# A change to a kernel

A Trainium2 kernel in Tile. Each change is traced through the code before it is run; then its result is given, and at the end why.

## The inputs

From the reference program:

~~~python
D_MODEL = 1024
BATCH = 1
SEQ = 512
DEPTH = 2
CHUNK = 64
Q_BLOCK = 128
N_MIXERS = 2
N_RET_LAYERS = (DEPTH + 1) // 2
N_DIFF_LAYERS = DEPTH // 2
MIX_WIDTH = D_MODEL
MEM_LEN = 256
MEM_HEADS = 4
MEM_HEAD_DIM = 64
MEM_WIDTH = MEM_HEADS * MEM_HEAD_DIM
MAIN_WIDTH = MIX_WIDTH - MEM_WIDTH
RET_HEADS = 6
RET_V_DIM = MAIN_WIDTH // RET_HEADS
RET_QK_DIM = RET_V_DIM // 2
DIFF_HEADS = 6
DIFF_HEAD_DIM = MAIN_WIDTH // (2 * DIFF_HEADS)
DIFF_V_DIM = 2 * DIFF_HEAD_DIM
IN_WIDTH = 3 * MAIN_WIDTH + MEM_WIDTH
FFN_DIM = -(-8 * D_MODEL // (3 * 256)) * 256
EPS = 1e-6
kernel_name = 'hybrid_retention_diffattn_block'
_drawn_inputs = setup_inputs
def setup_inputs(seed: int = 0) -> dict:
    key = jax.random.key(seed)
    ks = jax.random.split(key, 24)
    n = jax.random.normal
    f = jnp.float32
    def gain(k, shape):
        return 1.0 + 0.02 * n(k, shape, f)
    return {
        'x': n(ks[0], (BATCH, SEQ, D_MODEL), f),
        'mem': n(ks[1], (BATCH, MEM_LEN, D_MODEL), f),
        'attn_norm_w': gain(ks[2], (DEPTH, D_MODEL)),
        'w_in': n(ks[3], (DEPTH, D_MODEL, IN_WIDTH), f) * D_MODEL ** -0.5,
        'w_out': n(ks[4], (DEPTH, MIX_WIDTH, D_MODEL), f) * MIX_WIDTH ** -0.5,
        'mem_norm_w': gain(ks[5], (D_MODEL,)),
        'w_mem_kv': n(ks[6], (DEPTH, D_MODEL, 2 * MEM_WIDTH), f) * D_MODEL ** -0.5,
        'mem_q_norm_w': gain(ks[7], (DEPTH, MEM_HEAD_DIM)),
        'mem_k_norm_w': gain(ks[8], (DEPTH, MEM_HEAD_DIM)),
        'ret_gn_w': gain(ks[9], (N_RET_LAYERS, RET_HEADS, RET_V_DIM)),
        'diff_q_norm_w': gain(ks[10], (N_DIFF_LAYERS, DIFF_HEAD_DIM)),
        'diff_k_norm_w': gain(ks[11], (N_DIFF_LAYERS, DIFF_HEAD_DIM)),
        'diff_lambda_q1': 0.1 * n(ks[12], (N_DIFF_LAYERS, DIFF_HEAD_DIM), f),
        'diff_lambda_k1': 0.1 * n(ks[13], (N_DIFF_LAYERS, DIFF_HEAD_DIM), f),
        'diff_lambda_q2': 0.1 * n(ks[14], (N_DIFF_LAYERS, DIFF_HEAD_DIM), f),
        'diff_lambda_k2': 0.1 * n(ks[15], (N_DIFF_LAYERS, DIFF_HEAD_DIM), f),
        'diff_subln_w': gain(ks[16], (N_DIFF_LAYERS, DIFF_V_DIM)),
        'ffn_norm_w': gain(ks[17], (DEPTH, D_MODEL)),
        'w_gate_up': n(ks[18], (DEPTH, D_MODEL, 2 * FFN_DIM), f) * D_MODEL ** -0.5,
        'w_down': n(ks[19], (DEPTH, FFN_DIM, D_MODEL), f) * FFN_DIM ** -0.5,
    }
def setup_inputs(seed=0):
    import zlib
    import numpy as np
    out = dict(_drawn_inputs(seed))
    spreads = {}
    factors = {'mem_norm_w': 8.0,
     'mem_q_norm_w': 8.0,
     'mem_k_norm_w': 8.0,
     'ret_gn_w': 4.634,
     'diff_q_norm_w': 5.833,
     'diff_k_norm_w': 6.27,
     'diff_lambda_q2': 200.0,
     'diff_subln_w': 109.597,
     'ffn_norm_w': 2.803,
     'diff_lambda_q1': 2.959}
    for name, (base, spread) in spreads.items():
        noise = np.random.default_rng([zlib.crc32(name.encode()), seed]).standard_normal(out[name].shape)
        drawn = base * np.exp(spread * noise) if base else spread * noise
        out[name] = __import__('jax').numpy.asarray(drawn.astype(out[name].dtype))
    for name, factor in factors.items():
        out[name] = (out[name] * factor).astype(out[name].dtype)
    return out
~~~

## The kernel

This version passes the check below. Parts that the changes do not touch are left out, as marked.

~~~python
import heapq
import math
from contextlib import ExitStack
import numpy as np
import concourse.bass as bass
import concourse.tile as tile
from concourse import mybir
from concourse._compat import with_exitstack
from concourse.masks import make_identity
F32 = mybir.dt.float32
F32R = mybir.dt.float32r
AF = mybir.ActivationFunctionType
ALU = mybir.AluOpType
AX = mybir.AxisListType
P = 128
D = 1024
T = 512
M = 256
KT = D // P
TT = T // P
DEPTH = 2
H = 6
HM = 4
DH = 64
MAIN = 768
FFN = 2816
NF = FFN // P
EPS = 1e-6
LAM_INIT = 0.8 - 0.6 * math.exp(-0.3)
SUBS = ((0, 8), (8, 16), (16, 22))
CW = 1024
C_ATT, C_FFN, C_MEM = 0, 16, 32
C_MQ, C_MK, C_GN, C_DQ, C_DK, C_SUB, C_LAM = 40, 42, 44, 50, 51, 52, 53
NPAR = C_LAM + 4 * DH
def in_blocks(layer):
    r = lambda a, n: list(range(a, a + n))
    if layer == 0:
        out = [("v1", r(1280, 256) + r(2304, 256)), ("v0", r(768, 512))]
        for p in range(3):
            out += [(f"q{p}", r(p * P, P)), (f"k{p}", r(384 + p * P, P))]
        out += [(f"g{h}", r(1536 + h * P, P)) for h in range(H)]
    else:
        q0, q1, q2 = [(f"qk{p}", r(p * 256, 256) + r(768 + p * 256, 256)) for p in range(3)]
        v0, v1, qc = ("v0", r(1536, 512)), ("v1", r(2048, 256)), ("qc", r(2304, 256))
        out = [q0, v0, qc, q1, q2, v1]
    return out
KV_AT = (2, 0)
def chunk_specs():
    specs = []
    r = lambda a, n: list(range(a, a + n))
    for l in range(DEPTH):
        for j, (name, cols) in enumerate(in_blocks(l)):
            if j == KV_AT[l]:
                for i in range(4):
                    specs.append((("kv", l, i), "w_mem_kv", l, i * 256, 2, r(0, 512)))
            n = len(cols) // P
            for i in range(n):
                specs.append((("in", l, name, i), "w_in", l, i * (D // n), KT // n, cols))
        for d in range(KT):
            specs.append((("out", l, d), "w_out", l, 0, KT, r(d * P, P)))
        for s, (f0, f1) in enumerate(SUBS):
            for f in range(f0, f1):
                for u in range(2):
                    specs.append((("gu", l, f, u), "w_gate_up", l, 0, KT, r(u * FFN + f * P, P)))
            for d in range(KT):
                specs.append((("down", l, s, d), "w_down", l, f0 * P, f1 - f0, r(d * P, P)))
    return specs
SPECS = chunk_specs()
INDEX = {s[0]: i for i, s in enumerate(SPECS)}
DELAY = {("pe", "act"): 0.20, ("pe", "dve"): 0.20, ("act", "pe"): 0.23, ("act", "dve"): 0.14,
         ("act", "pool"): 0.17, ("dve", "pe"): 0.20, ("dve", "act"): 0.13, ("dve", "pool"): 0.16,
         ("pool", "pe"): 0.20, ("pool", "dve"): 0.06, ("pool", "act"): 0.08}
EARLY = 0.3
def region(ap):
    step = ap.ap[0][0]
    lo = ap.offset % step
    return ap.tensor.name, lo, lo + 1 + sum(s * (n - 1) for s, n in ap.ap[1:])
def free_size(ap):
    n = 1
    for d in ap.shape[1:]:
        n *= d
    return n
class Weave:
    def __init__(self):
        self.n, self.q = 0, []
        self.clock = {"pe": 0.0, "dve": 0.0, "act": 0.0, "pool": 0.0, "dma": 0.0}
        self.written = {}
        self.floor = self.last = self.cur = 0.0
    @property
    def t(self):
        return self.clock["pe"]
    def add(self, gen, delay=0.0):
        heapq.heappush(self.q, (self.t + delay, self.n, gen))
        self.n += 1
    def run(self, engine, us, outs, ins):
        start = max(self.clock[engine], self.floor)
        for ap in ins + outs:
            name, lo, hi = region(ap)
            for a, b, end, by in self.written.get(name, ()):
                if a < hi and lo < b and by != engine:
                    start = max(start, end + DELAY.get((by, engine), 0.0))
        end = self.clock[engine] = start + us
        for ap in outs:
            name, lo, hi = region(ap)
            w = [z for z in self.written.get(name, ()) if z[0] < lo or z[1] > hi]
            self.written[name] = w + [(lo, hi, end, engine)]
        self.last = end
        self.cur = max(self.cur, end + 0.2)
    def backlog(self):
        return max(self.clock["dve"], self.clock["act"]) - self.t
    def step(self):
        due, _, gen = heapq.heappop(self.q)
        self.clock["pe"] = max(self.t, due - EARLY)
        self.cur = 0.0
        try:
            delay = next(gen)
        except StopIteration:
            return
        due = max(self.t, self.cur) if delay is None else self.t + delay
        heapq.heappush(self.q, (due, self.n, gen))
        self.n += 1
    def pump(self):
        while self.q and self.q[0][0] <= self.t + EARLY:
            self.step()
    def until(self, cond):
        for _ in range(100000):
            if cond():
                return
            self.step()
        raise RuntimeError("the side streams wait for each other")
class Engine:
    def __init__(self, weave, name, engine):
        self.weave, self.name, self.engine = weave, name, engine
    def __getattr__(self, op):
        call = getattr(self.engine, op)
        def go(out, *args, **kw):
            named = [v for k, v in kw.items() if isinstance(v, bass.AP) and k != "accum_out"]
            ins = [v for v in args if isinstance(v, bass.AP)] + named
            outs = [out] + [v for k, v in kw.items() if k == "accum_out"]
            n = free_size(ins[0] if op == "tensor_reduce" else out)
            if self.name == "pe":
                us = max(0.107, n * 0.000417) * (1 if ins[0].dtype == F32R or op == "transpose" else 4)
            elif self.name == "act":
                us = 0.09 + 0.00084 * n + 0.19 * ("accum_out" in kw)
            elif self.name == "pool":
                us = 0.3 + 0.165 * n if kw.get("op") == ALU.pow else 0.17 + 0.0021 * n
            elif self.name == "dma":
                us = n * P * 4 / 360e3
            else:
                us = 0.07 + 0.00104 * n + 0.06 * any(free_size(v) == 1 and n > 1 for v in ins[1:])
            self.weave.run(self.name, us, outs, ins)
            return call(out, *args, **kw)
        return go
@with_exitstack
def body(ctx: ExitStack, tc: tile.TileContext, x_d, mem_d, w_d, par_d, dec_d, ali_d, out_d):
    nc = tc.nc
    const = ctx.enter_context(tc.tile_pool(name="const", bufs=1))
    sb = ctx.enter_context(tc.tile_pool(name="sb", bufs=1))
    ps = ctx.enter_context(tc.tile_pool(name="ps", bufs=1, space=bass.MemoryType.PSUM))
    W = Weave()
    V, A, G = Engine(W, "dve", nc.vector), Engine(W, "act", nc.scalar), Engine(W, "pool", nc.gpsimd)
    TE, DMA = Engine(W, "pe", nc.tensor), Engine(W, "dma", nc.sync)
    uid = [0]
    def nm(s):
        uid[0] += 1
        return f"{s}_{uid[0]}"
    def page(tag, shape, bufs, dt=F32):
        return sb.tile(shape, dt, tag=tag, name=nm(tag), bufs=bufs)
    CAP = {"wk": 12, "qk": 16, "zo": 6, "tab": 3, "ps": 8, "acc": 4, "o": 2}
    free = dict(CAP)
    banks = [0.0] * CAP["ps"]
    def need(tag, n, also=None):
        W.until(lambda: free[tag] >= n and (also is None or free[also] >= n))
        for z in (tag, also) if also else (tag,):
            free[z] -= n
    def take(**tags):
        while any(free[tag] < n for tag, n in tags.items()):
            yield 0.5
        for tag, n in tags.items():
            free[tag] -= n
    def give(tag, n):
        free[tag] += n
        if tag == "ps":
            for _ in range(n):
                heapq.heappush(banks, W.last)
    def wk(shape, dt=F32):
        return page("wk", shape, CAP["wk"] + 1, dt)
    def qk(shape, dt=F32R):
        return page("qk", shape, CAP["qk"], dt)
    def zo(shape, dt=F32):
        return page("zo", shape, CAP["zo"], dt)
    def tab(shape):
        return page("tab", shape, 3)
    def small(n):
        return page("sm", [P, n], 24)
    def bank():
        b = ps.tile([P, 512], F32, tag="ps", name=nm("ps"), bufs=CAP["ps"])
        W.written[region(b[:, :])[0]] = [(0, 512, heapq.heappop(banks), "dve")]
        return b
    def acc():
        need("ps", 1, "acc")
        return bank()
    def f(ap):
        return ap.bitcast(F32)
    ident = const.tile([P, P], F32, name="ident")
    make_identity(nc, ident)
    ones = const.tile([P, P], F32, name="ones")
    nc.vector.memset(ones, 1.0)
    mhalf = const.tile([P, 16], F32, name="mhalf")
    nc.vector.memset(mhalf, -0.5)
    mvH = const.tile([P, 2, HM, P], F32R, name="mvH")
    mvL = const.tile([P, 2, HM, P], F32R, name="mvL")
    nc.gpsimd.memset(f(mvH), 0.0)
    nc.gpsimd.memset(f(mvL), 0.0)
    mkH = const.tile([P, 2, M], F32R, name="mkH")
    mkL = const.tile([P, 2, M], F32R, name="mkL")
    xT = [const.tile([P, T], F32, name=f"xT{k}") for k in range(KT)]
    par = const.tile([P, NPAR], F32, name="par")
    der = const.tile([P, 8], F32, name="der")
    def col(c):
        return par[:, c:c + 1]
    def mm3(out, a, b, start, stop):
        (aH, aL), (bH, bL) = a, b
        TE.matmul(out, lhsT=aH, rhs=bH, start=start, stop=False)
        TE.matmul(out, lhsT=aH, rhs=bL, start=False, stop=False)
        TE.matmul(out, lhsT=aL, rhs=bH, start=False, stop=stop)
    def transpose(out, src):
        TE.transpose(out, src, ident)
    def split_h(dH, src, scale=None):
        if scale is None:
            A.activation(dH, src, AF.Copy)
        else:
            A.activation(dH, src, AF.Copy, scale=scale)
    def split_l(dH, dL, src, scale=None):
        if scale is None:
            V.tensor_tensor(dL, src, f(dH), op=ALU.subtract)
        else:
            V.scalar_tensor_tensor(dL, src, scale, f(dH), op0=ALU.mult, op1=ALU.subtract)
    def split(dH, dL, src, scale=None):
        split_h(dH, src, scale)
        split_l(dH, dL, src, scale)
    def split_later(*parts):
        for dH, _, *src in parts:
            split_h(dH, *src)
        yield
        for p in parts:
            split_l(*p)
    def power(dst, src, n):
        G.tensor_tensor(dst, src, mhalf[:, :n], op=ALU.pow)
    loaded, staged = {}, {}
    def stage_load(i):
        if i in loaded or i >= len(SPECS):
            return
        n = SPECS[i][4] * len(SPECS[i][5])
        raw = page("wr", [P, CW], 3)
        parts = 2 if i < 4 else 1
        cuts = [slice(j * n // parts, (j + 1) * n // parts) for j in range(parts)]
        for s in cuts:
            DMA.dma_start(raw[:, s], w_d[i][:, s])
        loaded[i] = raw, cuts, n
    def stage(i):
        if i in staged or i >= len(SPECS):
            return
        stage_load(i)
        raw, cuts, n = loaded[i]
        W.floor = W.t
        wH = page("wh", [P, CW], 3, F32R)
        wL = page("wl", [P, CW], 3, F32R)
        for s in cuts:
            split_h(wH[:, s], raw[:, s])
            if SPECS[i][0][0] == "in" and SPECS[i][0][1] == 1:
                G.tensor_tensor(wL[:, s], raw[:, s], f(wH[:, s]), op=ALU.subtract)
            else:
                split_l(wH[:, s], wL[:, s], raw[:, s])
        W.floor = 0.0
        staged[i] = [t[:, :n].rearrange("p (k n) -> p k n", k=SPECS[i][4]) for t in (wH, wL)]
    def chunk(*key):
        i = INDEX[key]
        for j in range(3 if i > 3 else 1):
            stage(i + j)
        return staged.pop(i)
    def xw_page():
        return page("xw", [P, T], 2 * KT, F32R)
    def add_square(sq_sum, s, first):
        if first:
            A.activation(sq_sum, s, AF.Square)
        else:
            sq = tab([P, T])[:, :sq_sum.shape[1]]
            A.activation(sq, s, AF.Square)
            G.tensor_tensor(sq_sum, sq_sum, sq, op=ALU.add)
    def sum_squares(srcs, ntok):
        sq_sum = tab([P, T])[:, :ntok]
        for k, s in enumerate(srcs):
            add_square(sq_sum, s, k == 0)
        return sq_sum
    class Norm:
        pass
    def token_norm(srcs, ntok, out, bc=False, sq_sum=None):
        n = ntok // P
        if sq_sum is None:
            sq_sum = sum_squares(srcs, ntok)
        yield
        yield from take(ps=1)
        pr = bank()
        for t in range(n):
            TE.matmul(pr[:, t:t + 1], lhsT=sq_sum[:, t * P:(t + 1) * P], rhs=ones[:, 0:1], start=True, stop=True)
        m, e, r = [page("r", [P, TT], 8)[:, :n] for _ in range(3)]
        V.tensor_scalar(m, pr[:, :n], 1.0 / D, EPS, op0=ALU.mult, op1=ALU.add)
        V.tensor_scalar(e, m, EPS, None, op0=ALU.mult)
        power(r, m, n)
        give("ps", 1)
        out.m, out.em, out.r = m, e, r
        if bc:
            yield from take(wk=1)
            diag = wk([P, T])
            for t in range(TT):
                V.tensor_scalar(diag[:, t * P:(t + 1) * P], ident, r[:, t:t + 1], None, op0=ALU.mult)
            yield
            give("wk", 1)
            yield from take(ps=1)
            pb = bank()
            TE.matmul(pb, lhsT=ones, rhs=diag, start=True, stop=True)
            out.bc = tab([P, T])
            A.activation(out.bc, pb, AF.Copy)
            give("ps", 1)
    def norm_x(c, bc=False):
        xw = []
        for k in range(KT):
            h_, l_ = xw_page(), xw_page()
            split(h_, l_, xT[k], scale=col(c + k))
            xw.append((h_, l_))
        nrm = Norm()
        W.add(token_norm(xT, T, nrm, bc))
        W.pump()
        return xw, nrm
    def first_norm(c, nrm):
        xw, sq_sum = [], tab([P, T])
        def before(i):
            for k in (2 * i, 2 * i + 1):
                h_, l_ = xw_page(), xw_page()
                split(h_, l_, xT[k], scale=col(c + k))
                xw.append((h_, l_))
            for k in (2 * i, 2 * i + 1):
                add_square(sq_sum, xT[k], k == 0)
            if i == 3:
                W.add(token_norm(None, T, nrm, sq_sum=sq_sum))
        return xw, before
    def tok_block(layer, name, xw, evac, before=lambda i: None):
        accs = []
        for i in range(4):
            before(i)
            wH, wL = chunk("in", layer, name, i)
            for t in range(TT):
                ts = slice(t * P, (t + 1) * P)
                if i == 0:
                    accs.append(acc())
                for kk in range(2):
                    k = 2 * i + kk
                    mm3(accs[t], (xw[k][0][:, ts], xw[k][1][:, ts]), (wH[:, kk, :], wL[:, kk, :]), k == 0, k == KT - 1)
                if i == 3:
                    evac(t, accs[t])
                W.pump()
    def tok_block_half(layer, name, xw, evac):
        ws = [chunk("in", layer, name, i) for i in range(2)]
        for t in range(TT):
            a = acc()
            ts = slice(t * P, (t + 1) * P)
            for k in range(KT):
                w = ws[k // 4]
                mm3(a[:, :256], (xw[k][0][:, ts], xw[k][1][:, ts]), (w[0][:, k % 4, :], w[1][:, k % 4, :]), k == 0, k == KT - 1)
                if k == KT - 1:
                    evac(t, a[:, :256])
                if k % 4 == 3:
                    W.pump()
    def feat_tile(a, w, acts, first=True, last=True):
        for i, (k, act) in enumerate(acts):
            mm3(a, (w[0][:, k, :], w[1][:, k, :]), act, first and i == 0, last and i == len(acts) - 1)
            W.pump()
    def group_norm(src, em, groups, dst):
        n = groups * DH
        sq = wk([P, n])
        A.activation(sq, src, AF.Square)
        ms = small(groups)
        V.tensor_reduce(ms, sq.rearrange("p (g d) -> p g d", d=DH), axis=AX.X, op=ALU.add)
        mt, q = small(groups), small(groups)
        V.tensor_scalar(mt, ms, 1.0 / DH, em, op0=ALU.mult, op1=ALU.add)
        power(q, mt, groups)
        yield
        V.tensor_tensor(dst.rearrange("p (g d) -> p g d", d=DH), src.rearrange("p (g d) -> p g d", d=DH),
                                q.unsqueeze(2).to_broadcast([P, groups, DH]), op=ALU.mult)
    def head_norm(z, po, em):
        sq = wk([P, TT, P])
        A.activation(sq, po.rearrange("p (t e) -> p t e", t=TT), AF.Square)
        ms, mt, q = small(TT), small(TT), small(TT)
        V.tensor_reduce(ms, sq, axis=AX.X, op=ALU.add)
        V.scalar_tensor_tensor(mt, ms, 1.0 / P, em, op0=ALU.mult, op1=ALU.add)
        power(q, mt, TT)
        yield
        V.tensor_tensor(z, po.rearrange("p (t e) -> p t e", t=TT), q.unsqueeze(2).to_broadcast([P, TT, P]), op=ALU.mult)
    def mem_load(layer):
        if layer == 0:
            free["qk"] -= 8
            hs, ls = [[qk([P, 2, M]) for _ in range(4)] for _ in range(2)]
        else:
            hs, ls = [[page("v", [P, 3, M], 8, F32R) for _ in range(3)] for _ in range(2)]
        raws = [zo([P, 2, M]) for _ in range(4)]
        n = 2 if layer == 0 else 3
        wm = [(hs[k // n][:, k % n, :], ls[k // n][:, k % n, :]) for k in range(KT)]
        srcs = [raws[k // 2][:, k % 2, :] for k in range(KT)]
        def load(kp):
            DMA.dma_start(raws[kp], mem_d[kp])
        def prepare(kp):
            for k in (2 * kp, 2 * kp + 1):
                split(*wm[k], srcs[k], scale=col(C_MEM + k))
        return wm, srcs, load, prepare
    def mem_kv(layer, mem, before=lambda i: None):
        wm, srcs, load, prepare = mem
        need("ps", 2, "o")
        accs = [bank() for _ in range(2)]
        for i in range(4):
            before(i)
            wH, wL = chunk("kv", layer, i)
            for m in range(2):
                ms = slice(m * P, (m + 1) * P)
# ... lines 425 to 428 left out
        if layer == 0:
            give("qk", 8)
        mem_norm = Norm()
        W.add(mem_side(layer, accs, srcs, mem_norm), 1.0)
        return mem_norm
    def mem_side(layer, accs, srcs, nrm):
        for m in range(2):
            for par_ in range(2):
                src = accs[m][:, 256:512].rearrange("p (a b d) -> p a b d", a=2, b=2)[:, :, par_, :]
                o = slice(par_ * DH, (par_ + 1) * DH)
                dH, dL = [z[:, m].rearrange("p (a b) d -> p a b d", b=2)[:, :, par_, o] for z in (mvH, mvL)]
                split(dH, dL, src)
        yield from token_norm(srcs, M, nrm)
        yield from take(wk=2)
        mkn = []
        for m in range(2):
            mkn.append(wk([P, 256]))
            yield from group_norm(accs[m][:, :256], nrm.em[:, m:m + 1], 4, mkn[m])
        give("ps", 2)
        give("o", 2)
        yield
        for m in range(2):
            yield from take(ps=1)
            pt = bank()
            for hp in range(2):
# ... lines 454 to 458 left out
        give("wk", 2)
        nrm.done = True
    def qc_evac(layer, t, a, nrm, qcs):
        while not hasattr(nrm, "r"):
            yield 1.0
        yield from take(wk=1)
        qn = wk([P, 256])
        yield from group_norm(a, nrm.em[:, t:t + 1], 4, qn)
        give("ps", 1)
        give("acc", 1)
        yield
        yield from take(ps=1)
        pt = bank()
        for hp in range(2):
            transpose(pt[:, hp * P:(hp + 1) * P], qn[:, hp * P:(hp + 1) * P])
        ts = slice(t * P, (t + 1) * P)
        yield from split_later((qcs[0][:, :, ts], qcs[1][:, :, ts], pt[:, :256].rearrange("p (a b) -> p a b", a=2),
                                der[:, layer:layer + 1]))
        give("wk", 1)
        give("ps", 1)
        qcs[2].append(t)
    def qc_pages():
        return page("qc", [P, 2, T], 2, F32R), page("qc", [P, 2, T], 2, F32R), []
    def mem_attention(qcs, mem_norm, opage, done, pages):
        while len(qcs[2]) < TT or not hasattr(mem_norm, "done"):
            yield 1.0
        yield
        for hp in range(2):
            yield from take(ps=1, o=1)
            po = bank()
            for par_ in range(2):
                rows = slice(par_ * DH, (par_ + 1) * DH)
                hm = 2 * hp + par_
                yield from take(wk=6)
                pts = [wk([P, 2, M]) for _ in range(2)]
                sums, rs = small(4), small(4)
                yield from take(ps=2)
                scs = [bank(), bank()]
                for t in range(TT):
                    mm3(scs[t // 2][:, t % 2 * M:(t % 2 + 1) * M], (qcs[0][rows, hp, t * P:(t + 1) * P], qcs[1][rows, hp, t * P:(t + 1) * P]),
                        (mkH[rows, hp, :], mkL[rows, hp, :]), True, True)
                for tp in range(2):
                    mn = small(2)
# ... lines 502 to 523 left out
                for m in range(2):
                    mm3(po, (mvH[:, m, hm, :], mvL[:, m, hm, :]), parts[m], par_ == 0 and m == 0, par_ == 1 and m == 1)
                give("wk", 6)
            yield from pages()
# ... lines 528 to 530 left out
            give("o", 1)
            done.append((oH, oL))
    def transpose_head(z):
        tb = bank()
        for t in range(TT):
            transpose(tb[:, t * P:(t + 1) * P], z[:, t, :])
        return tb
    def retention_layer(layer, xw, nrm, mem, before):
        vt = [(page("v", [P, MAIN], 8, F32R), page("v", [P, MAIN], 8, F32R)) for _ in range(TT)]
        qcs = qc_pages()
        oT, om, sg = {}, [], {}
        r2 = page("r", [P, TT], 8)
        def evac_v1(t, a):
            split(vt[t][0][:, 512:], vt[t][1][:, 512:], a[:, :256])
            W.add(qc_evac(layer, t, a[:, 256:512], nrm, qcs))
# ... lines 546 to 548 left out
        def evac_v0(t, a):
            split(vt[t][0][:, :512], vt[t][1][:, :512], a)
            give("ps", 1)
            give("acc", 1)
        tok_block(layer, "v0", xw, evac_v0)
        mem_norm = mem_kv(layer, mem, mem[3])
        W.until(lambda: hasattr(nrm, "r"))
        V.tensor_tensor(r2, nrm.r, nrm.r, op=ALU.mult)
        diag = wk([P, T])
        for t in range(TT):
            V.tensor_scalar(diag[:, t * P:(t + 1) * P], ident, nrm.r[:, t:t + 1], None, op0=ALU.mult)
        need("ps", 1)
        pb = bank()
        TE.matmul(pb, lhsT=ones, rhs=diag, start=True, stop=True)
        give("ps", 1)
        need("tab", 1)
        rb = tab([P, T])
        A.activation(rb, pb, AF.Copy)
        pairs = set()
        def qk_proj(p):
            res = []
            for c in "qk":
                a = acc()
                feat_tile(a, chunk("in", layer, f"{c}{p}", 0), list(enumerate(xw)))
                W.until(lambda: free["qk"] >= 7)
                need("qk", 2)
                pairs.add(f"{c}{p}")
                h_, l_ = qk([P, T]), qk([P, T])
                split(h_, l_, a)
                give("ps", 1)
                give("acc", 1)
                res.append((h_, l_))
            return res
        def attend(h, qh, kh):
            rows = slice((h % 2) * DH, (h % 2 + 1) * DH)
            yield from take(tab=1, qk=5)
            dec = tab([P, T])
            DMA.dma_start(dec, dec_d[h])
            big = [(qk([P, T]), qk([P, T])) for _ in range(2)]
            mid = qk([P, 2, 2 * P])
            place = [(big[0][0], big[0][1]), (big[1][0][:, :3 * P], big[1][1][:, :3 * P]),
                     (mid[:, 0, :], mid[:, 1, :]), (big[1][0][:, 3 * P:], big[1][1][:, 3 * P:])]
            sds = []
            yield from take(wk=4)
            for t in range(TT):
                n = T - t * P
                yield from take(ps=1)
                sc = bank()
                js = slice(t * P, (t + 1) * P)
                mm3(sc[:, :n], (kh[0][rows, js], kh[1][rows, js]), (qh[0][rows, t * P:], qh[1][rows, t * P:]), True, True)
                sds.append(wk([P, T])[:, :n])
                V.scalar_tensor_tensor(sds[t], sc[:, :n], r2[:, t:t + 1], dec[:, :n], op0=ALU.mult, op1=ALU.mult)
                give("ps", 1)
# ... lines 602 to 604 left out
                if t == 1:
                    yield
            give("tab", 1)
            if h % 2:
                give("qk", 4)
# ... lines 610 to 613 left out
            yield
            yield from take(ps=1, wk=1)
            po = bank()
            es = slice(h * P, (h + 1) * P)
# ... lines 618 to 623 left out
            yield
            yield from take(ps=1, zo=1)
            po = bank()
            for t in range(TT):
                transpose(po[:, t * P:(t + 1) * P], oe[:, t * P:(t + 1) * P])
            give("wk", 1)
            z = zo([P, TT, P])
            yield from head_norm(z, po, nrm.em)
            give("ps", 1)
            yield
            while h not in sg:
                yield 1.0
            yield from out_pages()
            yield from take(ps=1)
            tb = transpose_head(z)
            y = sg[h]
# ... lines 640 to 643 left out
            oT[h] = (oH, oL)
            give("zo", 1)
            give("wk", 1)
        started = [0]
        def out_pages():
            while free["qk"] < (2 if started[0] == H else 7 if "k2" in pairs else 11):
                yield 0.5
            yield from take(qk=2)
        def lane(p, qh, kh):
            for h in (2 * p, 2 * p + 1):
                while started[0] < h or W.backlog() > 4.0:
                    yield 0.5
                W.add(attend(h, qh, kh))
                yield 1.0
# ... lines 658 to 673 left out
    def diff_layer(layer, xw, nrm, mem_norm):
# ... lines 675 to 679 left out
        def evac_v0(t, a):
            W.until(lambda: hasattr(nrm, "r"))
            split(vt[t][0][:, :512], vt[t][1][:, :512], a, scale=nrm.r[:, t:t + 1])
            give("ps", 1)
            give("acc", 1)
            vready[0].add(t)
        def evac_v1(t, a):
            W.until(lambda: hasattr(nrm, "r"))
            split(vt[t][0][:, 512:], vt[t][1][:, 512:], a, scale=nrm.r[:, t:t + 1])
            give("ps", 1)
            give("acc", 1)
            vready[1].add(t)
# ... lines 692 to 710 left out
        def qk_proj(p):
            res, ready = [], []
            def evac(t, a):
                if t == 0:
                    need("qk", 8)
                    res.extend((qk([P, T]), qk([P, T])) for _ in range(4))
                W.add(evac_qk(res, t, a, ready))
            tok_block(layer, f"qk{p}", xw, evac)
            W.add(lane(p, res, ready))
        def unit(h, a, qT, kT, st):
# ... lines 721 to 739 left out
            for c in range(2):
                V.tensor_tensor_reduce(pr[c], scs[c][:, :n], st["ali"][:, T - n:], scale=1.0, scalar=3.0e38,
                                       op0=ALU.add, op1=ALU.min, accum_out=mn[:, c:c + 1])
                dst = st["s0"][:, a:a + 1] if c == 0 else s1[:, 0:1]
                A.activation(pr[c], pr[c], AF.Exp, bias=mn[:, c:c + 1], scale=-1.0, accum_out=dst)
            give("ps", 2)
            st["started"] = a + 1
            if a == TT - 1:
                give("tab", 1)
            yield
            V.reciprocal(s1[:, 1:2], s1[:, 0:1])
            V.scalar_tensor_tensor(rho, st["s0"][:, a:a + 1], lam, s1[:, 1:2], op0=ALU.mult, op1=ALU.mult)
            V.scalar_tensor_tensor(pr[0], pr[1], rho, pr[0], op0=ALU.mult, op1=ALU.add)
            st["done"].add(a)
            if a % 2 == 0:
                return
            yield
            while a - 1 not in st["done"]:
                yield 0.5
            yield from take(ps=u + 1)
            parts = []
            for i in range(u + 1):
                pt = bank()
                w = 0
                for b in (2 * i, 2 * i + 1):
                    for t in (a - 1, a):
                        if b <= t:
                            transpose(pt[:, w:w + P], st["p"][t][:, b * P:(b + 1) * P])
                            w += P
                parts.append((pt, w))
            parts = [(wk([P, T], F32R)[:, :w], wk([P, T], F32R)[:, :w], pt[:, :w]) for pt, w in parts]
            yield from split_later(*parts)
            give("ps", u + 1)
            yield
            while st["av"] != u or a not in vready[h // 4]:
                yield 0.5
            if u == 0:
                yield from take(ps=1, o=1)
                st["po"] = bank()
            st["av"] += 1
            po = st["po"]
            for b in range(a + 1):
                lo = P if b == a else 0
                w = b % 2 * 2 * P
                part = [z[:, w:w + 2 * P - lo] for z in parts[b // 2][:2]]
                mm3(po[:, (a - 1) * P + lo:(a + 1) * P], (vt[b][0][:, es], vt[b][1][:, es]), part, b == 0, b == a)
            give("wk", 2 * u + 2)
            if a < TT - 1:
                return
            yield from take(wk=1)
            oe = wk([P, T])
            A.activation(oe, po, AF.Copy)
            give("ps", 1)
            give("o", 1)
            yield
            yield from take(ps=1, zo=1, **({"qk": 2} if h < 4 else {}))
            po = bank()
            for t in range(TT):
                transpose(po[:, t * P:(t + 1) * P], oe[:, t * P:(t + 1) * P])
            give("wk", 1)
            es0 = small(TT)
            V.scalar_tensor_tensor(es0, st["s0"], EPS, st["s0"], op0=ALU.mult, op1=ALU.mult)
            z = zo([P, TT, P])
            yield from head_norm(z, po, es0)
            give("ps", 1)
            yield
            yield from take(ps=1)
            tb = transpose_head(z)
            o = qk if h < 4 else lambda s: xw_page()
            oH, oL = o([P, T]), o([P, T])
            yield from split_later((oH, oL, tb, subw))
            give("ps", 1)
            oT[h] = (oH, oL)
            give("zo", 1)
        lanes = []
        def lane(p, res, ready):
            while len(ready) < TT or len(lanes) < p:
                yield 1.0
            yield
            for i in range(2):
                yield from take(tab=1)
                st = {"ali": tab([P, T]), "s0": page("s0", [P, TT], 4), "av": 0, "started": 0, "p": {}, "done": set(),
                      "pages": [[], []]}
                DMA.dma_start(st["ali"], ali_d[2 * p + i])
                for a in range(TT):
                    while free["wk"] < 6 + 2 * (a // 2) or st["started"] < a or W.backlog() > 4.0:
                        yield 0.5
                    if a != 1:
                        yield from take(wk=2)
                        st["pages"][a // 2] += [wk([P, T]) for _ in range(2)]
                    W.add(unit(2 * p + i, a, res[i], res[2 + i], st))
                    yield 0.5
            lanes.append(p)
        W.add(mem_attention(qcs, mem_norm, lambda: zo([P, T], F32R), om, lambda: take(zo=2)))
        for name, _ in in_blocks(layer):
            if name == "v0":
                tok_block(layer, name, xw, evac_v0)
            elif name == "v1":
                tok_block_half(layer, name, xw, evac_v1)
            elif name == "qc":
                tok_block_half(layer, name, xw, lambda t, a: W.add(qc_evac(layer, t, a, nrm, qcs)))
            else:
                qk_proj(int(name[2]))
        return oT, om
    def add_x(d, a, last):
        V.tensor_tensor(xT[d], a, xT[d], op=ALU.add)
        give("ps", 1)
        give("acc", 1)
        if last:
            DMA.dma_start(out_d[d], xT[d])
    def out_proj(layer, oT, om, early):
        late = [h for h in range(H) if h not in early]
        def acts(heads):
            W.until(lambda: all(h in oT for h in heads))
            return [(h, oT[h]) for h in heads]
        def mems():
            W.until(lambda: len(om) == 2)
            return [(H + i, om[i]) for i in range(2)]
        ws, accs = [], []
        for d in range(3):
            ws.append(chunk("out", layer, d))
            accs.append(acc())
            feat_tile(accs[d], ws[d], acts(early) + mems(), True, False)
        for d in range(3):
            feat_tile(accs[d], ws[d], acts(late), False, True)
            add_x(d, accs[d], False)
        for d in range(3, KT):
            w = chunk("out", layer, d)
            a = acc()
            feat_tile(a, w, acts(early) + mems() + acts(late))
            add_x(d, a, False)
        free.update(CAP)
    def swiglu(accs, rb):
        gu = [wk([P, T]), wk([P, T])]
        for u in range(2):
            V.tensor_tensor(gu[u], accs[u], rb, op=ALU.mult)
            give("ps", 1)
            give("acc", 1)
        A.activation(gu[0], gu[0], AF.Silu)
        G.tensor_tensor(gu[1], gu[0], gu[1], op=ALU.mult)
        yH, yL = qk([P, T]), qk([P, T])
        split(yH, yL, gu[1])
        return yH, yL
    def ffn(layer):
        xw, nrm = norm_x(C_FFN + 8 * layer, True)
        for s, (f0, f1) in enumerate(SUBS):
            ys, pending = [], []
            for f_ in range(f0, f1):
                accs = [acc(), acc()]
                for u in range(2):
                    feat_tile(accs[u], chunk("gu", layer, f_, u), list(enumerate(xw)))
                pending.append(accs)
                if not hasattr(nrm, "bc") and len(pending) < 2:
                    continue
                W.until(lambda: hasattr(nrm, "bc"))
                ys += [swiglu(accs, nrm.bc) for accs in pending]
                pending = []
            for d in range(KT):
                a = acc()
                feat_tile(a, chunk("down", layer, s, d), list(enumerate(ys)))
                add_x(d, a, layer == DEPTH - 1 and s == len(SUBS) - 1)
    warm = small(1)
    A.activation(warm, ones[:, 0:1], AF.Exp)
# ... lines 903 to 905 left out
    for _ in range(10):
        TE.matmul(pw[:, :P], lhsT=ones, rhs=ones, start=True, stop=True)
    give("ps", 1)
    for i in range(4):
        for k in (2 * i, 2 * i + 1):
            DMA.dma_start(xT[k], x_d[k])
        if i < 3:
            stage_load(i)
    prod = wk([P, 2 * DH])
    lsum, lexp = small(2), small(2)
# ... lines 916 to 918 left out
    A.activation(lexp, lsum, AF.Exp)
    V.tensor_scalar(der[:, 0:2], par[:, C_MQ:C_MQ + 2], -(DH ** -0.5), None, op0=ALU.mult)
    V.tensor_tensor(der[:, 2:3], lexp[:, 1:2], lexp[:, 0:1], op=ALU.subtract)
    V.tensor_scalar(der[:, 2:3], der[:, 2:3], -LAM_INIT, None, op0=ALU.add)
    V.tensor_scalar(der[:, 3:4], col(C_SUB), 1.0 - LAM_INIT, None, op0=ALU.mult)
    V.tensor_scalar(der[:, 4:5], col(C_DQ), -(DH ** -0.5), None, op0=ALU.mult)
    nrm = Norm()
    xw, before = first_norm(C_ATT, nrm)
# ... lines 927 to 933 left out
    xw, nrm = norm_x(C_ATT + 8)
    out_proj(1, *diff_layer(1, xw, nrm, mem_norm), [0, 1, 2, 3])
    ffn(1)
def tables():
    p = np.arange(P)[:, None]
    c = np.arange(T)[None, :]
    dec = np.zeros((H, P, T), np.float32)
    ali = np.zeros((H, P, T), np.float32)
    for h in range(H):
        g = np.log(1.0 - 2.0 ** (-5.0 - h))
# ... lines 944 to 946 left out
        b = slope * np.abs(p + 384 - c).astype(np.float32)
        ali[h] = np.where((p < 64) & (c >= 448), np.float32(1.0e38), b)
    return dec, ali
def lay_out(inp):
    x = np.ascontiguousarray(inp["x"][0].T).reshape(KT, P, T)
# ... lines 952 to 958 left out
    for l in range(DEPTH):
        par[:, C_ATT + 8 * l:C_ATT + 8 * l + 8] = inp["attn_norm_w"][l].reshape(KT, P).T
        par[:, C_FFN + 8 * l:C_FFN + 8 * l + 8] = inp["ffn_norm_w"][l].reshape(KT, P).T
        par[:, C_MQ + l] = np.tile(inp["mem_q_norm_w"][l], 2)
        par[:, C_MK + l] = np.tile(inp["mem_k_norm_w"][l], 2)
    par[:, C_MEM:C_MEM + 8] = inp["mem_norm_w"].reshape(KT, P).T
    par[:, C_GN:C_GN + H] = inp["ret_gn_w"][0].T
    par[:, C_DQ] = np.tile(inp["diff_q_norm_w"][0], 2)
    par[:, C_DK] = np.tile(inp["diff_k_norm_w"][0], 2)
    par[:, C_SUB] = inp["diff_subln_w"][0]
    lam = [inp[f"diff_lambda_{n}"][0] for n in ("q1", "k1", "q2", "k2")]
    par[:, C_LAM:] = np.broadcast_to(np.concatenate(lam)[None], (P, 4 * DH))
    return x, mem, w, par
def kernel(**inputs):
    import concourse.bacc as _bacc
    from concourse.bass_utils import run_bass_kernel_spmd as _run
    inp = {k: np.asarray(v) for k, v in inputs.items()}
    arrays = dict(zip(("x_t", "mem_t", "w_t", "par_t"), lay_out(inp)))
    arrays["dec_t"], arrays["ali_t"] = tables()
    nc = _bacc.Bacc("TRN2", target_bir_lowering=False, num_devices=1)
    aps = [nc.dram_tensor(k, a.shape, F32, kind="ExternalInput").ap() for k, a in arrays.items()]
    out = nc.dram_tensor("out_t", (KT, P, T), F32, kind="ExternalOutput").ap()
    with tile.TileContext(nc) as tc:
        body(tc, *aps, out)
    r = _run(nc, [arrays], core_ids=[0])
    y = np.asarray(r.results[0]["out_t"]).reshape(D, T)
    return np.ascontiguousarray(y.T).reshape(1, T, D)
~~~

## The check

Each version is built for the chip and then run in the instruction-level simulator with its race detector on. The run must end, and the outputs must be finite and agree with the reference within bounds. A version can fail by a data race, a semaphore race, a deadlock, NaN or inf, wrong values, a read of memory that it has not written, or a refusal by the build. The simulator fills memory that was never written with NaN and refuses most reads of bytes that still belong to an earlier tile. Tile gives a tile its slot at its first write; tiles of one tag take their slots in the order in which the code first writes them, while other ready work may be reordered; a deadlock over slots is found when the kernel is built.

## Change 1, to the kernel above

~~~diff
--- before.py
+++ after.py
@@ -98,7 +98,7 @@
             name, lo, hi = region(ap)
             for a, b, end, by in self.written.get(name, ()):
                 if a < hi and lo < b and by != engine:
-                    start = max(start, end + DELAY.get((by, engine), 0.0))
+                    start = max(start, end + DELAY.get((by, engine), 2.0))
         end = self.clock[engine] = start + us
         for ap in outs:
             name, lo, hi = region(ap)
@@ -148,6 +148,8 @@
                 us = n * P * 4 / 360e3
             else:
                 us = 0.07 + 0.00104 * n + 0.06 * any(free_size(v) == 1 and n > 1 for v in ins[1:])
+            if self.name == "dma":
+                self.weave.clock["dma"] = max(self.weave.clock["dma"], self.weave.t)
             self.weave.run(self.name, us, outs, ins)
             return call(out, *args, **kw)
         return go
@@ -192,7 +194,7 @@
     def tab(shape):
         return page("tab", shape, 3)
     def small(n):
-        return page("sm", [P, n], 24)
+        return page("sm", [P, n], 34)
     def bank():
         b = ps.tile([P, 512], F32, tag="ps", name=nm("ps"), bufs=CAP["ps"])
         W.written[region(b[:, :])[0]] = [(0, 512, heapq.heappop(banks), "dve")]
@@ -274,10 +276,13 @@
                 split_l(wH[:, s], wL[:, s], raw[:, s])
         W.floor = 0.0
         staged[i] = [t[:, :n].rearrange("p (k n) -> p k n", k=SPECS[i][4]) for t in (wH, wL)]
-    def chunk(*key):
+    def chunk(*key, ahead=2):
         i = INDEX[key]
-        for j in range(3 if i > 3 else 1):
+        for j in range(ahead + 1 if i > 3 else 1):
             stage(i + j)
+        top = max(staged)
+        for j in range(top + 1, top + 3):
+            stage_load(j)
         return staged.pop(i)
     def xw_page():
         return page("xw", [P, T], 2 * KT, F32R)
@@ -295,15 +300,19 @@
         return sq_sum
     class Norm:
         pass
-    def token_norm(srcs, ntok, out, bc=False, sq_sum=None):
+    def token_norm(srcs, ntok, out, bc=False, sq_sum=None, after=lambda: None):
         n = ntok // P
         if sq_sum is None:
+            yield from take(tab=2)
             sq_sum = sum_squares(srcs, ntok)
+        give("tab", 1)
+        after()
         yield
         yield from take(ps=1)
         pr = bank()
         for t in range(n):
             TE.matmul(pr[:, t:t + 1], lhsT=sq_sum[:, t * P:(t + 1) * P], rhs=ones[:, 0:1], start=True, stop=True)
+        give("tab", 1)
         m, e, r = [page("r", [P, TT], 8)[:, :n] for _ in range(3)]
         V.tensor_scalar(m, pr[:, :n], 1.0 / D, EPS, op0=ALU.mult, op1=ALU.add)
         V.tensor_scalar(e, m, EPS, None, op0=ALU.mult)
@@ -316,10 +325,10 @@
             for t in range(TT):
                 V.tensor_scalar(diag[:, t * P:(t + 1) * P], ident, r[:, t:t + 1], None, op0=ALU.mult)
             yield
-            give("wk", 1)
-            yield from take(ps=1)
+            yield from take(ps=1, tab=1)
             pb = bank()
             TE.matmul(pb, lhsT=ones, rhs=diag, start=True, stop=True)
+            give("wk", 1)
             out.bc = tab([P, T])
             A.activation(out.bc, pb, AF.Copy)
             give("ps", 1)
@@ -335,6 +344,7 @@
         return xw, nrm
     def first_norm(c, nrm):
         xw, sq_sum = [], tab([P, T])
+        free["tab"] -= 2
         def before(i):
             for k in (2 * i, 2 * i + 1):
                 h_, l_ = xw_page(), xw_page()
@@ -361,7 +371,7 @@
                     evac(t, accs[t])
                 W.pump()
     def tok_block_half(layer, name, xw, evac):
-        ws = [chunk("in", layer, name, i) for i in range(2)]
+        ws = [chunk("in", layer, name, i, ahead=2 - i) for i in range(2)]
         for t in range(TT):
             a = acc()
             ts = slice(t * P, (t + 1) * P)
@@ -404,6 +414,7 @@
         else:
             hs, ls = [[page("v", [P, 3, M], 8, F32R) for _ in range(3)] for _ in range(2)]
         raws = [zo([P, 2, M]) for _ in range(4)]
+        free["zo"] -= 4
         n = 2 if layer == 0 else 3
         wm = [(hs[k // n][:, k % n, :], ls[k // n][:, k % n, :]) for k in range(KT)]
         srcs = [raws[k // 2][:, k % 2, :] for k in range(KT)]
@@ -438,7 +449,7 @@
                 o = slice(par_ * DH, (par_ + 1) * DH)
                 dH, dL = [z[:, m].rearrange("p (a b) d -> p a b d", b=2)[:, :, par_, o] for z in (mvH, mvL)]
                 split(dH, dL, src)
-        yield from token_norm(srcs, M, nrm)
+        yield from token_norm(srcs, M, nrm, after=lambda: give("zo", 4))
         yield from take(wk=2)
         mkn = []
         for m in range(2):
@@ -584,6 +595,7 @@
             yield from take(tab=1, qk=5)
             dec = tab([P, T])
             DMA.dma_start(dec, dec_d[h])
+            yield 3.0
             big = [(qk([P, T]), qk([P, T])) for _ in range(2)]
             mid = qk([P, 2, 2 * P])
             place = [(big[0][0], big[0][1]), (big[1][0][:, :3 * P], big[1][1][:, :3 * P]),
@@ -803,6 +815,8 @@
             yield from head_norm(z, po, es0)
             give("ps", 1)
             yield
+            while h >= 4 and not projected:
+                yield 0.5
             yield from take(ps=1)
             tb = transpose_head(z)
             o = qk if h < 4 else lambda s: xw_page()
@@ -811,19 +825,21 @@
             give("ps", 1)
             oT[h] = (oH, oL)
             give("zo", 1)
-        lanes = []
+        lanes, projected = [], []
         def lane(p, res, ready):
             while len(ready) < TT or len(lanes) < p:
                 yield 1.0
             yield
             for i in range(2):
                 yield from take(tab=1)
-                st = {"ali": tab([P, T]), "s0": page("s0", [P, TT], 4), "av": 0, "started": 0, "p": {}, "done": set(),
+                st = {"ali": tab([P, T]), "s0": page("s0", [P, TT], 6), "av": 0, "started": 0, "p": {}, "done": set(),
                       "pages": [[], []]}
                 DMA.dma_start(st["ali"], ali_d[2 * p + i])
                 for a in range(TT):
                     while free["wk"] < 6 + 2 * (a // 2) or st["started"] < a or W.backlog() > 4.0:
                         yield 0.5
+                    if a == 0 and i == 0:
+                        yield 3.0
                     if a != 1:
                         yield from take(wk=2)
                         st["pages"][a // 2] += [wk([P, T]) for _ in range(2)]
@@ -840,6 +856,7 @@
                 tok_block_half(layer, name, xw, lambda t, a: W.add(qc_evac(layer, t, a, nrm, qcs)))
             else:
                 qk_proj(int(name[2]))
+        projected.append(True)
         return oT, om
     def add_x(d, a, last):
         V.tensor_tensor(xT[d], a, xT[d], op=ALU.add)
@@ -857,12 +874,13 @@
             return [(H + i, om[i]) for i in range(2)]
         ws, accs = [], []
         for d in range(3):
-            ws.append(chunk("out", layer, d))
+            ws.append(chunk("out", layer, d, ahead=2 - d))
             accs.append(acc())
             feat_tile(accs[d], ws[d], acts(early) + mems(), True, False)
         for d in range(3):
             feat_tile(accs[d], ws[d], acts(late), False, True)
             add_x(d, accs[d], False)
+            stage(INDEX["out", layer, d] + 3)
         for d in range(3, KT):
             w = chunk("out", layer, d)
             a = acc()
@@ -978,7 +996,7 @@
     nc = _bacc.Bacc("TRN2", target_bir_lowering=False, num_devices=1)
     aps = [nc.dram_tensor(k, a.shape, F32, kind="ExternalInput").ap() for k, a in arrays.items()]
     out = nc.dram_tensor("out_t", (KT, P, T), F32, kind="ExternalOutput").ap()
-    with tile.TileContext(nc) as tc:
+    with tile.TileContext(nc) as tc, tc.manual_schedule():
         body(tc, *aps, out)
     r = _run(nc, [arrays], core_ids=[0])
     y = np.asarray(r.results[0]["out_t"]).reshape(D, T)
~~~

### Trace

**Step 1. The diff, hunk by hunk.**
1. `DELAY.get(..., 2.0)`: model clock only.
2. `clock["dma"]` raised to the PE clock: model only.
3. Tag `sm`: 24 to 34 slots.
4. `chunk(ahead=2)`, plus `stage_load` of `top+1` and `top+2` (tags `wh`, `wl`, `wr`, 3 slots each).
5. `token_norm` counts tag `tab` and calls `after()`.
6. In the `bc` branch, `give("wk", 1)` moves behind the matmul and a `tab` is taken.
7. `first_norm` subtracts 2 `tab`.
8. `tok_block_half` uses `ahead=2 - i`.
9. `mem_load` subtracts 4 `zo`; `mem_side` gives them back through `after`.
10. `attend` gets `yield 3.0` after the `dec` DMA.
11. `unit` waits for `projected` when `h >= 4`; the list is filled after the block loop.
12. `s0`: 4 to 6 slots; `yield 3.0` in `lane`.
13. `out_proj`: `ahead=2 - d`, then `stage(INDEX + 3)`.
14. `tc.manual_schedule()` is entered around `body`.

**Step 2. What hunk 14 demands.** By its name it keeps each engine in code order; its definition is not printed and the Trainium skill does not say. The skill page on PSUM states that the ScalarE, VectorE and GpSimdE queues are strict FIFO, so a first write that waits for a slot holds everything behind it on that engine. The test per tag is therefore: at each first write, are fewer than `bufs` tiles written whose last use is still later in the code? If so, waits only point backwards. Data dependences remain Tile's work.

**Step 3. Weight slots (hunks 4, 8, 13).** First trips: i = 0 to 3 stage one chunk each. For i = 4, chunks 4, 5, 6 are staged; chunk 3's matmuls are already emitted, so 3 slots suffice. In a middle trip chunk i stages only i+2, into the slot of i-1. `tok_block_half` keeps i and i+1: the first call stages to i+2, and the second, with ahead 1, stages to i+2 again. Live: 3.

`out_proj`: d = 0, 1, 2 with ahead 2, 1, 0 stage exactly out 0, 1, 2. After the late matmuls of d = 0, `stage(... + 3)` writes chunk 3 into the slot of chunk 0; d = 1 and 2 bring in 4 and 5. Then `chunk("out", layer, 3)` finds 3, 4, 5 staged. With the old window, chunks 3 and 4 would have been written before the late matmuls of 0; the new lines keep that out.

Raw pages: with `top` split, loads of top+1 and top+2 reuse pages whose splits are emitted. `max(staged)` runs before `pop(i)`, so the dictionary is not empty. At the end, `i >= len(SPECS)` returns.

**Step 4. `tab`, 3 slots.** `first_norm` holds 2 (`sq_sum` and a running `sq`); `token_norm` gives one after the last square and one after the `pr` matmuls. Each `sq` is written and read with no yield between, so one live slot covers the chain. `mem_side` waits in `take(tab=2)`. Then `need("tab", 1)` covers `rb`, and each `attend` takes one. In `ffn`, 2 are taken and given, then 1 is kept for `out.bc`; 2 remain for layer 1 and its two norms take them in turn. The lanes use one each. The count never passes 3, and `free.update(CAP)` comes when `rb` belongs to a finished layer; its readers are in lines left out.

**Step 5. `zo`, 6 slots.** `raws` are 4 pages, now counted. `after()` runs once all squares reading `srcs` are emitted, and the splits reading them come earlier. Layer 1: `mem_attention` takes 2 twice and keeps 4, leaving 2 for `z`; each `z` is given back after `transpose_head`. Could `free.update(CAP)` fall between the subtraction and the give, leaving 10? That needs `mem_load(1)` before `out_proj(0)` returns. The call lies in lines left out (927 to 933). The chunk order puts the kv chunks of layer 1 after the last `down` of layer 0, which fixes `mem_kv` but not `mem_load`. This remains open.

**Step 6. `xw`, 16 slots.** `xw` of layer 1 fills all 16. Heads 4 and 5 write `xw_page()` for `oH`, `oL`. Written before the last projection matmul, these would have no free slot. `while h >= 4 and not projected` precedes `take(ps=1)` and the split; `projected.append(True)` follows the block loop. A waiting head holds one `zo` and no bank, because `give("ps", 1)` is above the loop. Does the main stream need that head first? `v1` needs only `acc()` pages, and `out_proj` starts after the append. Heads 4 and 5 also need `vready[1]`, filled by `v1`, the last block. No circle.

**Step 7. `wk`, 13 slots for a count of 12.** The extra page serves `sq` in `group_norm` and `head_norm`, written and reduced with no yield. `parts` in `unit` are uncounted, but the `p` pages have their last use in the transposes emitted just above, and `give("wk", 2 * u + 2)` equals what `lane` took: 2 for u = 0, 4 for u = 1. The moved give for `diag` now stands after its reader. The `yield 3.0` in `lane` separates the test `free["wk"] < 6` from `take(wk=2)`. Could this strand a head? It may take the last 2 pages, but other holders want at most 1 (`oe`) and `mem_attention` waits for 6 holding none within that trip. Head 2p-1 can finish once `oe` gets a page, and the 2 return at u = 0. Not a cycle in the printed lines.

**Step 8. `s0`, `sm`, `r`.** There are 6 heads and 6 `s0` slots, so `s0` can never block. `r` in layer 0: 3 + 3 + `r2` = 7 of 8. `sm`: some allocations are hidden (`unit`, `evac_qk`), so live tiles cannot be totalled; the slots only grew.

**Step 9. SBUF bytes per partition**, at 32-byte padding. Constants 512 + 512 + 64 + 8192 + 4096 + 16384 + 1248 + 32 = 31040. `wk` 26624, `qk` 32768, `zo` 12288, `tab` 6144, weights 36864, `xw` 32768, `r` 256, `v` 24576, `qc` 8192: running total 211520. `s0` 6 × 32 = 192, `sm` 34 × 32 = 1088: 212800. The skill page on SBUF gives about 208 KiB usable, so only a few bytes remain. An `sm` width above 8 floats would have made the earlier version exceed the limit too (211520 + 128 + 1536 = 213184), so 32 bytes per slot agrees with a passing base. Hidden pages of another tag would likewise already have counted there; the growth is 384 bytes.

**Step 10. The remaining order questions.** `dec` and `ali` DMAs share `nc.sync` with the weight loads. Each is issued after `take(tab=1)`, so its slot's last reader is already emitted. `yield 3.0` in `attend` comes after the `qk=5` take and only delays allocation. `v`: 6 pages for layer 1's memory are read in `mem_kv`, before `vt` is written in `diff_layer`. `qk` in `ffn`: at most 8 × 2 = 16, read by `down` before the next group writes. Arithmetic is untouched: no operand or scale changes, so values should hold.

**Step 11. Weighing.** No printed line leads to a fault. Remaining risks, in the order met: the tight space, then a slot deadlock through hidden `sm` tiles or the place of `mem_load(1)`. The riskiest new access is the fixed-order write of `oH`, `oL` for heads 4 and 5 into `xw` slots, closed by `while h >= 4 and not projected`. The forecast is a pass, with deadlock as the likeliest alternative.

Verdict before the run: it passes the check (chance of passing: 75 in 100).

### Result

The version passed the check.

## Why change 1 passed

A near version deadlocked:

~~~text
DeadlockException: Deadlock detected!
Tile wh_1093_5333 (needed by I-5335, InstActivation from kernel.py::154) is waiting for a slot of tag 'wh' of pool 'sb' (bufs=3); all of that tag's slots are held by wh_1044_5128, wh_1056_5189, wh_1090_5327.
Tile wr_1143_5564 (needed by I-5565, InstDMACopy from kernel.py::154) is waiting for a slot of tag 'wr' of pool 'sb' (bufs=3); all of that tag's slots are held by wr_1058_5193, wr_1092_5331, wr_1095_5337.
If the tiles on a line above must be live at the same time, raise bufs= for their tag or give some of them another tag.
  line 999, in kernel: with tile.TileContext(nc) as tc, tc.manual_schedule():
~~~

From that version to this one:

~~~diff
--- before.py
+++ after.py
@@ -372,5 +372,5 @@
                 W.pump()
     def tok_block_half(layer, name, xw, evac):
-        ws = [chunk("in", layer, name, i) for i in range(2)]
+        ws = [chunk("in", layer, name, i, ahead=2 - i) for i in range(2)]
         for t in range(TT):
             a = acc()
~~~

One tight place is `tok_block_half`. It fetches both chunks before its first matmul, so chunks c and c+1 are both still to be read. With `ahead=2 - i` the first call stages c, c+1 and c+2, and the second adds nothing: three live pages in `wh`, which has 3 slots.

The near version left both calls at ahead 2. Its second call also staged c+3, a fourth page written before any matmul reading c. The message shows that count: `wh_1093_5333` waits on an InstActivation, the split that writes a `wh` page, while three other pages hold all slots. Those pages likely belong to one such block; the message does not name it. The `wr` line likely follows, since a raw page is released only after its splits.

The deciding rule comes from the code and the message: in emitted order a first write is safe when it needs only slots whose last readers come earlier. Under `manual_schedule` ScalarE stops at that split. TensorE likely stops at woven side work needing ScalarE, before the last matmuls reading c.

The kernel before change 1 had the same window, `range(3 if i > 3 else 1)`. It lacked `manual_schedule`, so other ready work could be reordered. The near version yielded no program, so nothing reaches a chip.

The trace in hindsight. The forecast was right. Step 3 decided it: it recounted `tok_block_half`, found that the second call "stages to i+2 again", and closed at 3 live pages; the near version's fourth page confirms that count. 

Step 2 inferred the meaning of `manual_schedule` from its name; the near deadlock fits it. Steps 4, 5, 7, 8, 9 and 10 leaned partly on left-out lines. For this build the pass settles the doubts about the place of `mem_load(1)`, the hidden `sm` tiles and the few spare bytes.

To carry over. When a kernel is fixed to emitted order, count for each prefetch window the pages written before the oldest page's last reader is emitted. Where the full look-ahead would write more pages than the tag has slots, a block that fetches two chunks before its first matmul can take a shorter look-ahead on the second fetch, or more slots (`bufs=`).
